# Retiming of the third token block's load, row-norm, turn and store steps within the first large-product group

A Trainium2 kernel in Tile, reviewed for correctness before it was run.

## The reference

~~~python
import math
import jax, jax.numpy as jnp
from jax import lax
import numpy as np
D_MODEL = 2048
BATCH = 1
SEQ = 1024
DEPTH = 1
DEC_BATCH = 1
DEC_SEQ = 512
PAST_LEN = 128
N_MEM = 256
DIL_PAIRS = ((128, 1), (512, 4), (2048, 16))
N_DIL = 3
A_HEADS = 4
A_HD = 128
A_WIDTH = A_HEADS * A_HD
B_HEADS = 8
Q_LORA = 512
KV_LORA = 512
D_NOPE = 128
D_ROPE = 64
D_V = 128
B_WIDTH = B_HEADS * D_V
ROPE_BASE = 10000.0
Q_BLOCK = 128
C_HEADS = 4
C_HD = 128
C_WIDTH = C_HEADS * C_HD
D_MIX = A_WIDTH + B_WIDTH + C_WIDTH
N_BUCKETS = 32
MAX_DISTANCE = 1024
EPS = 1e-6
NEG = -1e30
IN_SIZES = (N_DIL * A_WIDTH, A_WIDTH, A_WIDTH, A_WIDTH,
            Q_LORA, KV_LORA, D_ROPE, B_WIDTH,
            C_WIDTH, C_WIDTH)
D_IN = sum(IN_SIZES)
kernel_name = 'hybrid_dilated_mla_memory_encoder'
def rmsnorm(x, g):
    xf = x.astype(jnp.float32)
    y = xf * lax.rsqrt(jnp.mean(xf * xf, axis=-1, keepdims=True) + EPS)
    return (y * g.astype(jnp.float32)).astype(x.dtype)
def t5_bucket(rel):
    nb = N_BUCKETS // 2
    max_exact = nb // 2
    bucket = jnp.where(rel > 0, nb, 0)
    n = jnp.abs(rel)
    nf = jnp.maximum(n, 1).astype(jnp.float32)
    large = max_exact + (jnp.log(nf / max_exact) / math.log(MAX_DISTANCE / max_exact)
                         * (nb - max_exact)).astype(jnp.int32)
    large = jnp.minimum(large, nb - 1)
    return bucket + jnp.where(n < max_exact, n, large)
def dilated_attention(q, k, v, bias_table, window, dil):
    Bn, S, H, E = q.shape
    blk = window // (2 * dil)
    L = S // dil
    nb = -(-L // blk)
    Lp = nb * blk
    def to_res(t):
        return t.reshape(Bn, L, dil, H, E).transpose(0, 2, 1, 3, 4)
    qr = jnp.pad(to_res(q), ((0, 0), (0, 0), (0, Lp - L), (0, 0), (0, 0))).reshape(Bn, dil, nb, blk, H, E)
    def windows(t):
        tp = jnp.pad(to_res(t), ((0, 0), (0, 0), (blk, Lp - L + blk), (0, 0), (0, 0)))
        tp = tp.reshape(Bn, dil, nb + 2, blk, H, E)
        return jnp.concatenate([tp[:, :, 0:nb], tp[:, :, 1:nb + 1], tp[:, :, 2:nb + 2]], axis=3)
    kw, vw = windows(k), windows(v)
    qi = jnp.arange(blk)[:, None]
    kj = jnp.arange(3 * blk)[None, :]
    rel = kj - blk - qi
    bias = bias_table.astype(jnp.float32)[t5_bucket(rel * dil)].transpose(2, 0, 1)
    key_l = jnp.arange(nb)[:, None] * blk - blk + kj
    valid = (jnp.abs(rel)[None] <= blk) & ((key_l >= 0) & (key_l < L))[:, None, :]
    s = jnp.einsum('bdnqhe,bdnkhe->bdnhqk', qr, kw, preferred_element_type=jnp.float32) * (E ** -0.5)
    s = jnp.where(valid[None, None, :, None], s + bias[None, None, None], NEG)
    m = jnp.max(s, axis=-1, keepdims=True)
    p = jnp.exp(s - m)
    den = jnp.sum(p, axis=-1, keepdims=True)
    o = jnp.einsum('bdnhqk,bdnkhe->bdnqhe', (p / den).astype(v.dtype), vw)
    lse = (m + jnp.log(den))[..., 0].swapaxes(3, 4)
    def from_res(t):
        t = t.reshape(Bn, dil, Lp, *t.shape[4:])[:, :, :L]
        return t.swapaxes(1, 2).reshape(Bn, S, *t.shape[3:])
    return from_res(o), from_res(lse)
def apply_rope(t):
    S = t.shape[1]
    inv = ROPE_BASE ** (-jnp.arange(0, D_ROPE, 2, dtype=jnp.float32) / D_ROPE)
    ang = jnp.arange(S, dtype=jnp.float32)[:, None] * inv[None, :]
    shape = (1, S) + (1,) * (t.ndim - 3) + (D_ROPE // 2,)
    cos, sin = jnp.cos(ang).reshape(shape), jnp.sin(ang).reshape(shape)
    tf = t.astype(jnp.float32)
    t1, t2 = tf[..., :D_ROPE // 2], tf[..., D_ROPE // 2:]
    return jnp.concatenate([t1 * cos - t2 * sin, t1 * sin + t2 * cos], axis=-1).astype(t.dtype)
def mla_attention(q_nope, q_rope, k_nope, k_rope, v):
    Bn, S, H, _ = q_nope.shape
    nq = S // Q_BLOCK
    scale = (D_NOPE + D_ROPE) ** -0.5
    def blocks(t):
        return t.reshape(Bn, nq, Q_BLOCK, *t.shape[2:]).swapaxes(0, 1)
    def one_block(args):
        qn, qr = args
        s = (jnp.einsum('bqhe,bkhe->bhqk', qn, k_nope, preferred_element_type=jnp.float32)
             + jnp.einsum('bqhe,bke->bhqk', qr, k_rope, preferred_element_type=jnp.float32)) * scale
        p = jax.nn.softmax(s, axis=-1)
        return jnp.einsum('bhqk,bkhe->bqhe', p.astype(v.dtype), v)
    o = lax.map(one_block, (blocks(q_nope), blocks(q_rope)))
    return o.swapaxes(0, 1).reshape(Bn, S, H, D_V)
def memory_attention(q, mem, mem_gain, w_mem_kv):
    Bn, S = q.shape[:2]
    M = mem.shape[1]
    mkv = (rmsnorm(mem, mem_gain) @ w_mem_kv).reshape(Bn, M, 2, C_HEADS, C_HD)
    mk, mv = mkv[:, :, 0], mkv[:, :, 1]
    s = jnp.einsum('bshe,bmhe->bhsm', q, mk, preferred_element_type=jnp.float32) * (C_HD ** -0.5)
    p = jax.nn.softmax(s, axis=-1)
    return jnp.einsum('bhsm,bmhe->bshe', p.astype(mv.dtype), mv).reshape(Bn, S, C_WIDTH)
def hybrid_layer(x, mem, pre_gain, w_in, q_gain, w_uq, kv_gain, w_ukv, mem_gain, w_mem_kv,
                 w_out, post_gain, rel_bias):
    Bn, S, _ = x.shape
    h = rmsnorm(x, pre_gain)
    offsets = [int(v) for v in np.cumsum(IN_SIZES)[:-1]]
    a_q, a_k, a_v, a_g, b_cq, b_ckv, b_kr, b_g, c_q, c_g = jnp.split(h @ w_in, offsets, axis=-1)
    qa = a_q.reshape(Bn, S, N_DIL, A_HEADS, A_HD)
    ka = a_k.reshape(Bn, S, A_HEADS, A_HD)
    va = a_v.reshape(Bn, S, A_HEADS, A_HD)
    outs, lses = [], []
    for g, (win, dil) in enumerate(DIL_PAIRS):
        o, l = dilated_attention(qa[:, :, g], ka, va, rel_bias[:, g * A_HEADS:(g + 1) * A_HEADS], win, dil)
        outs.append(o)
        lses.append(l)
    alpha = jax.nn.softmax(jnp.stack(lses, axis=0), axis=0)
    oa = jnp.einsum('gbsh,gbshe->bshe', alpha, jnp.stack(outs, axis=0).astype(jnp.float32))
    ya = oa.reshape(Bn, S, A_WIDTH).astype(x.dtype) * jax.nn.silu(a_g)
    qb = (rmsnorm(b_cq, q_gain) @ w_uq).reshape(Bn, S, B_HEADS, D_NOPE + D_ROPE)
    q_nope, q_rope = qb[..., :D_NOPE], apply_rope(qb[..., D_NOPE:])
    kvb = (rmsnorm(b_ckv, kv_gain) @ w_ukv).reshape(Bn, S, B_HEADS, D_NOPE + D_V)
    k_nope, vb = kvb[..., :D_NOPE], kvb[..., D_NOPE:]
    k_rope = apply_rope(b_kr)
    yb = mla_attention(q_nope, q_rope, k_nope, k_rope, vb).reshape(Bn, S, B_WIDTH) * jax.nn.silu(b_g)
    yc = memory_attention(c_q.reshape(Bn, S, C_HEADS, C_HD), mem, mem_gain, w_mem_kv) * jax.nn.silu(c_g)
    y = jnp.concatenate([ya, yb, yc], axis=-1) @ w_out
    return x + rmsnorm(y, post_gain)
def setup_inputs(seed: int = 0) -> dict:
    key = jax.random.key(seed)
    ks = jax.random.split(key, 16)
    def w(k, shape, fan_in):
        return jax.random.normal(k, shape, jnp.float32) * (fan_in ** -0.5)
    def gain(k, dim):
        return 1.0 + 0.01 * jax.random.normal(k, (DEPTH, dim), jnp.float32)
    return {
        'x_prompt': jax.random.normal(ks[0], (BATCH, SEQ, D_MODEL), jnp.float32),
        'x_sample': jax.random.normal(ks[1], (DEC_BATCH, DEC_SEQ, D_MODEL), jnp.float32),
        'mem_prompt': jax.random.normal(ks[2], (BATCH, N_MEM, D_MODEL), jnp.float32),
        'mem_sample': jax.random.normal(ks[3], (DEC_BATCH, N_MEM, D_MODEL), jnp.float32),
        'pre_gain': gain(ks[4], D_MODEL),
        'w_in': w(ks[5], (DEPTH, D_MODEL, D_IN), D_MODEL),
        'q_gain': gain(ks[6], Q_LORA),
        'w_uq': w(ks[7], (DEPTH, Q_LORA, B_HEADS * (D_NOPE + D_ROPE)), Q_LORA),
        'kv_gain': gain(ks[8], KV_LORA),
        'w_ukv': w(ks[9], (DEPTH, KV_LORA, B_HEADS * (D_NOPE + D_V)), KV_LORA),
        'mem_gain': gain(ks[10], D_MODEL),
        'w_mem_kv': w(ks[11], (DEPTH, D_MODEL, 2 * C_WIDTH), D_MODEL),
        'w_out': w(ks[12], (DEPTH, D_MIX, D_MODEL), D_MIX),
        'post_gain': gain(ks[13], D_MODEL),
        'rel_bias': 0.5 * jax.random.normal(ks[14], (N_BUCKETS, N_DIL * A_HEADS), jnp.float32),
    }
def reference(x_prompt, x_sample, mem_prompt, mem_sample, pre_gain, w_in, q_gain, w_uq, kv_gain, w_ukv,
              mem_gain, w_mem_kv, w_out, post_gain, rel_bias):
    def trunk(x, mem):
        for l in range(DEPTH):
            x = hybrid_layer(x, mem, pre_gain[l], w_in[l], q_gain[l], w_uq[l], kv_gain[l], w_ukv[l],
                             mem_gain[l], w_mem_kv[l], w_out[l], post_gain[l], rel_bias)
        return x
    y_prompt = trunk(x_prompt, mem_prompt)
    y_sample = trunk(x_sample, mem_sample)
    return (y_prompt, y_sample)
_drawn_inputs = setup_inputs
def setup_inputs(seed=0):
    import zlib
    import numpy as np
    out = dict(_drawn_inputs(seed))
    spreads = {}
    factors = {'pre_gain': 4.446, 'q_gain': 8.0, 'kv_gain': 8.0, 'mem_gain': 8.0, 'post_gain': 7.833}
    for name, (base, spread) in spreads.items():
        noise = np.random.default_rng([zlib.crc32(name.encode()), seed]).standard_normal(out[name].shape)
        drawn = base * np.exp(spread * noise) if base else spread * noise
        out[name] = __import__('jax').numpy.asarray(drawn.astype(out[name].dtype))
    for name, factor in factors.items():
        out[name] = (out[name] * factor).astype(out[name].dtype)
    return out
~~~

## The kernel before

This version read memory that it had not written, or went out of bounds:

~~~text
RuntimeError: Attempt to read data for sbuf tensor ss_8231 (id: 1098) accessed memory that's potentially conflicting with
  - ss_5339 (line 266, id: 708)
~~~

Parts that the change does not touch are left out, as marked.

~~~python
from contextlib import ExitStack
import numpy as np
import concourse.bass as bass
import concourse.tile as tile
from concourse import mybir
from concourse.masks import make_identity
from concourse._compat import with_exitstack
F32 = mybir.dt.float32
F32R = mybir.dt.float32r
AF = mybir.ActivationFunctionType
ALU = mybir.AluOpType
AX = mybir.AxisListType
IN_ORDER = {mybir.EngineType.PE, mybir.EngineType.Activation, mybir.EngineType.DVE, mybir.EngineType.Pool,
            mybir.EngineType.SP}
PSUM = bass.MemoryType.PSUM
DRAM = bass.MemoryType.DRAM
P = 128
D = 2048
NC_D = D // P
T_P, T_S = 1024, 512
NT = T_P + T_S
N_MEM = 256
EPS = 1e-6
A_SCALE = 128 ** -0.5
B_SCALE = 192 ** -0.5
N_B = 32
DILS = (1, 4, 16)
U_LEN = 384
MASKED = 1e30
REQS = ((0, T_P), (T_P, T_S))
C_AQ, C_AK, C_AV, C_AG = 0, 1536, 2048, 2560
C_CQ, C_CKV, C_KR, C_BG = 3072, 3584, 4096, 4160
C_XQ, C_XG = 5184, 5696
def shape_constants():
# ... lines 35 to 47 left out
    rope = np.stack([np.tile(cos, (4, 1)), np.concatenate([-sin, sin, -sin, sin])])
# ... lines 49 to 59 left out
def hybrid_layer(ctx: ExitStack, tc: tile.TileContext, x_prompt, x_sample, mem_prompt, mem_sample,
# ... lines 61 to 66 left out
    consts = ctx.enter_context(tc.tile_pool(name="consts", bufs=1))
    dram = ctx.enter_context(tc.tile_pool(name="scratch", bufs=1, space=DRAM))
    def pool(**kw):
        return tc.tile_pool(reuse_waits="tile", **kw)
    def scratch(name, shape):
        return dram.tile(list(shape), F32, name=name)
# ... lines 73 to 91 left out
    WO = [[scratch(f"wo{n}{cb}", (P, 8 * 512)) for n in range(4)] for cb in range(2)]
    biasT = [scratch(f"biasT{i}", (P, 4, w)) for i, w in enumerate((256, 256, P, P))]
    u_rows = [scratch(f"u{g}", (4, U_LEN)) for g in range(3)]
    ident = consts.tile([P, P], F32, name="ident")
    make_identity(nc, ident)
    eps = consts.tile([P, 1], F32, name="eps")
    nc.vector.memset(eps, EPS)
    warm = consts.tile([P, 1], F32, name="warm")
    nc.scalar.activation(warm, eps, AF.Copy, scale=2.0)
    def gain_columns(name, g, n):
        t = consts.tile([P, n], F32, name=name)
# ... lines 103 to 113 left out
    with ExitStack() as ph:
# ... lines 115 to 121 left out
        LEAD = 4
        steps, before, after = [], Timeline(), Timeline()
        def ring(name, *shape):
            return rp.tile([P] + list(shape), F32, tag="ring", name=name)
        def product_bank():
            return ps_m.tile([P, 512], F32, tag="m", name="m")
        def turn_bank():
            return ps_t.tile([P, 512], F32, tag="t", name="t")
        def stage():
            return sp.tile([P, 512], F32, tag="st", name="st")
        def store_parts(out, st, i):
            H = ep.tile([P, 512], F32R, tag="junk" + "vs"[i % 2], name="H")
# ... lines 134 to 137 left out
        def split_weights(shape, src, scale=1.0, engine=nc.vector):
            H = op.tile([P] + shape, F32R, tag="H", name="wH")
            L = op.tile([P] + shape, F32R, tag="L", name="wL")
# ... lines 141 to 147 left out
        def row_squares(x, parts, ss):
            for i, k, engine in parts:
                junk = ep.tile([P, 512], F32, tag="junk" + engine, name="junk")
# ... lines 151 to 165 left out
        OPS = ("A11", "A12", "S3", "S2", "A22", "S1", "S4")
        MI = 13
        MP = (4,30)
        gains = {}
        mem = {"ss": ep.tile([P, 4, 4], F32, name="mss"), "rc": ep.tile([P, 4], F32, name="mrc")}
# ... lines 171 to 188 left out
        def mem_turn(c):
            k = c // 4
            if c % 4 == 0:
                mem["h", k] = [ap[mem_tags[k]].tile([P, 4, 512], F32R, tag=mem_tags[k] + x, name="m" + x) for x in "HL"]
            H, L = (t[:, c % 4, :] for t in mem["h", k])
# ... lines 194 to 203 left out
        def mem_rows():
            mem["rr"] = as_rows(mem["rc"], 4, ep.tile([P, 512], F32, tag="sq", name="mrr"))
# ... lines 206 to 231 left out
        def load_other_gains():
# ... lines 233 to 235 left out
            gains["ones"] = ep.tile([P, 2], F32, name="ones")
# ... lines 237 to 256 left out
        QUARTERS = (("A11", "A12"), ("A21", "A22"))
# ... lines 258 to 263 left out
        def x_squares(b, t, k, i):
            if (b, t) not in ss:
                ss[b, t] = ep.tile([P, 2, 4], F32, tag="ss", name="ss", bufs=2)
            row_squares(X[b, t, k], [(i, 0, "s"), (i, 1, "v")], lambda i, j: ss[b, t][:, i, 2 * k + j:2 * k + j + 1])
        def x_inverse(b, t):
            rc[b, t] = ep.tile([P, 2], F32, tag="rc", name="rc", bufs=2)
            inverse_rms(rc[b, t], ss[b, t])
        def x_spread(b, t):
            rows[b, t] = as_rows(rc[b, t], 2, stage() if b == 1 else ep.tile([P, 512], F32, tag="T3", name="rr", bufs=2))
# ... lines 273 to 287 left out
        def place_first(n):
            tag = {"A11": "A22H", "A12": "A22L"}.get(n)
            return ap["A22"].tile([P, 8, 256], F32, tag=tag, name="h") if tag else place_ring(n)
        def place_ring(n):
            return ring("h", 8, 256)
        SUMS = {"S3": ("A11", "A21", -1), "S1": ("A21", "A22", 1), "S2": ("A22", "S3", -1), "S4": ("A12", "S2", -1)}
# ... lines 294 to 303 left out
        def split_operand(b, n, i):
            if i == 0:
                A[b, n] = tuple(ap[n].tile([P, 8, 256], F32R, tag=n + x, name=n + x) for x in "HL")
            H, L = (t[:, 4 * i:4 * i + 4, :] for t in A[b, n])
# ... lines 308 to 310 left out
        SUMS_W = {}
        def pair(b, col, dest, finish, scale=1.0):
# ... lines 313 to 320 left out
            def t3(i):
                T3[i] = ep.tile([P, 4, P], F32, tag="T3", name="T3", bufs=2)
# ... lines 323 to 407 left out
        def key_rope(b):
# ... lines 409 to 415 left out
            def prep(j, i):
                W = op.tile([P, 4, P], F32R, tag="H", name="rW")
# ... lines 418 to 422 left out
            def run(j, i):
                if j == i == 0:
                    K["acc"] = product_bank()
                W = parts.pop((j, i))
                for t, n in (((0, "A11"), (1, "S1")), ((0, "A12"),), ((1, "A22"),))[j]:
                    a = K["acc"][:, 256 * t:256 * t + 256]
                    hH, hL = A[b, n]
                    for c in range(4):
                        first, last = j == t == i == c == 0, (j, i, c) == (1 + t, 1, 3)
                        nc.tensor.matmul(a, lhsT=W[:, c, :], rhs=hH[:, 4 * i + c, :], start=first, stop=last,
                                         skip_group_check=True)
                        nc.tensor.matmul(a[:64], lhsT=W[:, c, :64], rhs=hL[:, 4 * i + c, :], start=False, stop=last,
                                         skip_group_check=True)
            def leave():
                low, st = stage()[:64], stage()[:64]
# ... lines 438 to 446 left out
        CR, SQ = {}, {}
# ... lines 448 to 458 left out
        def low_rank_square(kind, s, first):
            if first:
                SQ[kind] = ep.tile([P, 512], F32, tag="sq", name="sq")
                nc.scalar.activation(SQ[kind], s, AF.Square)
            else:
                s2 = ep.tile([P, 512], F32, tag="junks", name="s2")
                nc.scalar.activation(s2, s, AF.Square)
                nc.vector.tensor_add(SQ[kind], SQ[kind], s2)
        def low_rank_sums(kind):
            pc = turn_bank()
            for t in range(4):
                nc.tensor.matmul(pc[:, 2 * t:2 * t + 2], lhsT=SQ[kind][:, P * t:P * t + P], rhs=gains["ones"], start=True,
                                 stop=True)
            SQ[kind] = ep.tile([P, 4, 2], F32, tag="col", name="col", bufs=2)
            nc.scalar.activation(SQ[kind], pc[:, :8].rearrange("p (a b) -> p a b", b=2), AF.Sqrt, bias=eps, scale=1.0 / 512)
# ... lines 474 to 483 left out
        SLOT = (("A11", "A12"), ("S3", "S2"), ("A22", "S1"))
        hY = {n: scratch(f"hy{n}", (P, 8 * 512)) for n in ("S1", "S3", "S4")}
        krp = scratch("krp", (64, 512))
        PARTS, Y = {}, {}
# ... lines 488 to 501 left out
        def big_split(n, slot, i):
            tag = SLOT[slot][i]
            A["y", n, i] = H, L = tuple(ap[tag].tile([P, 4, 512], F32R, tag=tag + x, name=n + x) for x in "HL")
# ... lines 505 to 507 left out
        def big_part(name):
            return ep.tile([P, 512], F32, tag="T3", name=name, bufs=2)
# ... lines 510 to 608 left out
        def big_low_rank(kind, u):
            row = lambda n: slice(P * (2 * u + n), P * (2 * u + n) + P)
            def dest(b, n):
                if (b, n) == (1, 0):
                    return None
                if u == 0 and n == 1 and ("y", kind, b) not in CR:
                    CR["y", kind, b] = CR[kind] = ap["S4"].tile([P, 4, 512], F32, tag="S4" + ("H" if kind == "q" else "L"),
# ... lines 616 to 629 left out
        def big_key_rope(group):
# ... lines 631 to 638 left out
            def prep(j, i):
                W = op.tile([P, 4, P], F32R, tag="H", name="rW")
# ... lines 641 to 645 left out
            def run(j, n, i):
# ... lines 647 to 649 left out
                W = parts.pop((j, i))
                hH, hL = A["y", n, i]
                for c in range(4):
                    nc.tensor.matmul(K["acc"], lhsT=W[:, c, :], rhs=hH[:, c, :], start=first and c == 0,
                                     stop=last and c == 3, skip_group_check=True)
                    nc.tensor.matmul(K["acc"][:64], lhsT=W[:, c, :64], rhs=hL[:, c, :], start=False,
                                     stop=last and c == 3, skip_group_check=True)
            def leave():
                low, st = stage()[:64], stage()[:64]
# ... lines 659 to 671 left out
        BT = {}
        def bias_fetch():
            t = ring("brow", D)
            BT["fl"] = ep.tile([P, P], F32, name="fl")
# ... lines 676 to 679 left out
        def bias_rows(g):
            ub = BT["ub"]
            pu = turn_bank()
            nc.tensor.matmul(pu[:4, :130], lhsT=BT["rb"][:, 4 * g:4 * g + 4], rhs=BT["oh"][:, 130 * g:130 * g + 130],
                             start=True, stop=True)
            nc.vector.memset(ub, MASKED)
            nc.vector.tensor_copy(ub[:, 127:256], pu[:4, :129])
            nc.sync.dma_start(u_rows[g], ub)
        def hankel(g, off, parts, w):
            u = u_rows[g]
            return bass.AP(tensor=u.tensor, offset=u.offset + off, ap=[[1, parts], [U_LEN, 4], [1, w]])
        kinds = ((0, P, 256), (1, P, 256), (2, 64, P), (2, 32, P))
        def bias_load(k):
            g, blk, w = kinds[k]
            t = ring("hk", 2, 4, 256)
            BT[k] = t
            hk = t[:, 0]
            if blk == P:
                nc.sync.dma_start(hk, hankel(g, 0, P, 256))
            else:
                nc.vector.memset(hk[:, :, :P], MASKED)
                for i in range(P // blk):
                    q0 = P - blk - blk * i
                    nc.sync.dma_start(hk[q0:q0 + blk, :, blk * i:blk * i + blk], hankel(2, 192 - blk, blk, blk))
        def bias_turn(k, h):
            w = kinds[k][2]
            pb = turn_bank()
            nc.tensor.matmul(pb[:, :w], lhsT=BT["fl"], rhs=BT[k][:, 0, h, :w], start=True, stop=True)
            nc.vector.tensor_copy(BT[k][:, 1, h, :w], pb[:, :w])
            if h == 3:
                nc.sync.dma_start(biasT[k], BT[k][:, 1, :, :w])
        def out_load(cb, c):
            WOT[cb, c] = t = ring("wo", 2, 1024)
            for k in range(2):
                r = 1024 * k + P * c
                nc.sync.dma_start(t[:, k, :], w_out[r:r + P, 1024 * cb:1024 * cb + 1024])
            if c % 4 == 0:
                WOT[cb, "t3"] = ring("wo3", 4, 512)
        def out_sums(cb, c, i):
            lo, hi = slice(0, 512), slice(512, 1024)
            t, t3 = WOT[cb, c], WOT[cb, "t3"][:, c % 4, :]
            sub = nc.gpsimd.tensor_sub
            if i == 0:
                sub(t3, t[:, 1, hi], t[:, 0, hi])
            elif i == 1:
                sub(t[:, 0, lo], t[:, 0, hi], t[:, 0, lo])
            elif i == 2:
                sub(t[:, 0, hi], t[:, 1, hi], t[:, 0, lo])
            else:
                sub(t[:, 1, lo], t[:, 1, lo], t[:, 0, hi])
        def out_store(cb, c):
            t = WOT.pop((cb, c))
            for n, src in ((0, t[:, 0, :512]), (1, t[:, 0, 512:]), (3, t[:, 1, :512])):
                nc.sync.dma_start(WO[cb][n][:, 512 * c:512 * c + 512], src)
            if c % 4 == 3:
                nc.sync.dma_start(WO[cb][2][:, 512 * c - 1536:512 * c + 512], WOT[cb, "t3"].rearrange("p c n -> p (c n)"))
        WOT = {}
        AT={"A11": 2, "A12": 4, "S3": 6, "S2": 8, "A22": 13, "S1": 15, "S4": 17}
        def quarters(b, at, place, kept):
            for t in range(2):
                load, squares, inverse, turn, pace = at[t]
                for k in range(2):
                    before.put(load, x_load, b, t, k)
                    for i in range(2):
                        before.put(squares + pace * (2 * k + i) // 4, x_squares, b, t, k, i)
                before.put(inverse, x_inverse, b, t)
                before.put(turn - (2 if kept else 1), x_spread, b, t)
                for k in range(2):
                    for c in range(0, 8, 2):
                        before.put(turn + pace * (8 * k + c) // 8, x_turn, b, t, k, c, place)
                    if kept:
                        before.put(turn + pace * (k + 1), h_store, b, QUARTERS[t][k], QUARTERS[t][k])
        def operands(b, t0, splits):
            for n in splits:
                for i in range(2):
                    before.put(t0 + splits[n] + i, split_operand, b, n, i)
        def sums(b, t0, at, places, pace):
            for n in at:
                for i in range(2):
                    before.put(t0 + at[n] + pace * i, combine, b, n, places[n], i, nc.vector)
        quarters(0, ((8, 10, 12, 15, 2), (10, 13, 15, 18, 2)), place_first, False)
        sums(0, 0, {"S3": 22, "S1": 24, "S2": 25, "S4": 27}, {"S3": "A11", "S1": "A21", "S2": "A11", "S4": "A12"},
             1)
        operands(0, 0, {"A11": 19, "A12": 20, "S3": 23, "S2": 26, "S1": 28, "S4": 32, "A22": 35})
        plain = lambda n: stage()
        start = len(steps)
        for u in range(2):
            pair(0, C_CQ + 256 * u, *low_rank(0, "q", u))
            if u == 0:
                key_rope(0)
        for u in range(2):
            pair(0, C_CKV + 256 * u, *low_rank(0, "kv", u))
        rest = []
        for c, n, scale, out, kind in ((C_AQ, 6, -A_SCALE, qaT, "copy"), (C_XQ, 2, A_SCALE, xqT, "parts"), (C_AV, 2, 1.0, None, ""),
                                       (C_AG, 2, 1.0, agT, "silu"), (C_BG, 4, 1.0, bgT, "silu"), (C_XG, 2, 1.0, xgT, "silu"),
                                       (C_AK, 2, 1.0, kaT, "copy")):
            for u in range(n):
                col = c + 256 * u
                if out is None:
                    pair(0, col, plain, store_tokens(0, 256 * u), scale)
                    rest.append((col, *big_tokens(256 * u), scale))
                else:
                    ends = [store(out[2 * u:2 * u + 2], b, kind) for b in range(3)]
                    pair(0, col, plain, ends[0], scale)
                    rest.append((col, None, lambda b, n, st, ends=ends: ends[b](n, st), scale))
        end = len(steps)
        s = start + 6 + 14 * 5
        before.put(s, bias_fetch)
        for g in range(3):
            before.put(s + 7 + 2 * g, bias_rows, g)
        for k in range(4):
            before.put(s + 14 + 14 * k, bias_load, k)
            for h in range(4):
                before.put(s + 20 + 14 * k + h, bias_turn, k, h)
        quarters(1, [(s, s + 5, s + 9, s + 14, 6) for s in (end - 10 * 14, end - 6 * 14)], place_ring, True)
        for n, slot, i, load, split in (("A11", 0, 0, 17, 11), ("A11", 0, 1, 15, 8), ("A12", 1, 0, 12, 5), ("A12", 1, 1, 10, 2)):
            before.put(end - load, big_load, n, i)
            before.put(end - split, big_split, n, slot, i)
        groups = []
        for g in range(3):
            groups.append(len(steps))
            for k, u in enumerate((0, 1, 0, 1)):
                kind = ("q", "kv")[k // 2]
                big_pair(g, (C_CQ, C_CKV)[k // 2] + 256 * u, *big_low_rank(kind, u), 1.0)
                if k == 0:
                    big_key_rope(g)
            for a in rest:
                big_pair(g, *a)
        g0, g1, g2 = groups
        quarters(2, [(s, s + 4, s + 7, s + 10, 8) for s in (g0 + 6, g0 + 28)], place_ring, True)
        for i in range(2):
            s = g0 + 54 + 16 * i
            for n in ("A11", "A21", "A22", "A12"):
                before.put(s + 3 * (n == "A12"), big_load, n, i)
            before.put(s + 3, big_sum, "S3", "A11", "A21", "A11", i)
            before.put(s + 4, big_store, "S3", i)
            before.put(s + 5, big_sum, "S1", "A21", "A22", "A21", i, 1)
            before.put(s + 6, big_store, "S1", i)
            before.put(s + 7, big_sum, "S2", "A22", "S3", "A22", i)
            before.put(s + 9, big_sum, "S4", "A12", "S2", "A12", i)
            before.put(s + 10, big_split, "S2", 2, i)
            before.put(s + 11, big_store, "S4", i)
        for g, n, slot, i, load, split in ((g1, "S1", 0, 0, 10, 3), (g1, "S1", 0, 1, 9, 2), (g1, "S4", 1, 0, 7, 1), (g1, "S4", 1, 1, 5, -1),
                                           (g2, "S3", 2, 0, 11, 5), (g2, "S3", 2, 1, 10, 4), (g2, "A22", 0, 0, 8, 2), (g2, "A22", 0, 1, 6, 0)):
            before.put(g - load, big_load, n, i)
            before.put(g - split, big_split, n, slot, i)
        for i in range(16):
            s = g1 + 8 + 8 * i
            before.put(s, out_load, i // 8, i % 8)
            for k in range(4):
                before.put(s + 3 + k, out_sums, i // 8, i % 8, k)
            before.put(s + 7, out_store, i // 8, i % 8)
        n_steps, ready = len(steps), 0
        with tc.manual_schedule(engines=IN_ORDER):
            for t in range(-LEAD, n_steps):
                now[0] = t
                before.run(t)
                while ready < min(n_steps, t + (2 if t < 20 else LEAD) + 1):
                    steps[ready][0]()
                    ready += 1
                if t >= 0:
                    steps[t][1]()
                after.run(t)
        now[0] = n_steps
        last_leave = lambda rest=before, at=n_steps: rest.run(at)
    with ExitStack() as ph:
        lp = ph.enter_context(pool(name="lp", bufs=3))
        cp = ph.enter_context(pool(name="cp", bufs=3))
        vp = ph.enter_context(pool(name="vp", bufs=3))
        tp = ph.enter_context(pool(name="tp", bufs=2))
        qp = ph.enter_context(pool(name="qp", bufs=1))
        def bank():
            return ps.tile([P, 512], F32, tag="acc", name="acc")
        CN = {}
        def halves(t):
            return t[:, 0], t[:, 1]
        def fetch_c(kind, s):
            CN[kind, s] = []
            for c in range(0, 4, 2):
                raw = lp.tile([P, 2, 512], F32, tag="craw", name="craw", bufs=2)
                nc.sync.dma_start(raw, cT[kind][P * c:P * c + 2 * P, 512 * s:512 * s + 512].rearrange(
                    "(c p) t -> p c t", p=P))
                CN[kind, s].append(raw)
        def split_c(kind, s, engine):
            H, L = halves(cp.tile([P, 2, 4, 512], F32R, tag="c", name="c"))
            for i, raw in enumerate(CN[kind, s]):
                c = slice(2 * i, 2 * i + 2)
                nc.scalar.copy(H[:, c, :], raw)
                engine.tensor_sub(L[:, c, :], raw, f(H[:, c, :]))
            CN[kind, s] = (H, L)
        W, RAW = {}, {}
        def fetch(key, src):
            raw = lp.tile([P, 4, P], F32, tag="sraw", name="sraw")
            if isinstance(src, tuple):
                for i, s in enumerate(src):
                    nc.sync.dma_start(raw[:, :, 64 * i:64 * i + 64], s)
            else:
                nc.sync.dma_start(raw, src)
            RAW[key] = raw
        def split_w(key):
            H = lp.tile([P, 4, P], F32R, tag="sH", name="sH", bufs=2)
            L = lp.tile([P, 4, P], F32R, tag="sL", name="sL", bufs=2)
            nc.scalar.copy(H, RAW[key])
            nc.vector.tensor_sub(L, RAW[key], f(H))
            W[key] = (H, L)
        def up_block(kind, key, s, out, scale):
            wH, wL = W[key]
            H, L = CN[kind, s]
            a = bank()
            for c in range(4):
                for i, (wt, ht) in enumerate(((wH, H), (wH, L), (wL, H))):
                    nc.tensor.matmul(a, lhsT=wt[:, c, :], rhs=ht[:, c, :], start=(c == 0 and i == 0),
                                     stop=(c == 3 and i == 2))
            def leave_rotated():
                x = vp.tile([P, 2, 512], F32, tag="vH", name="qrx", bufs=3)
                nc.vector.tensor_scalar(x[:, 0, :], a, scale, None, op0=ALU.mult)
                for i in range(4):
                    j = i + 1 - 2 * (i % 2)
                    nc.sync.dma_start(x[32 * i:32 * i + 32, 1, :], x[32 * j:32 * j + 32, 0, :])
                rotated.append((x, out, s))
            def leave():
                if key[0] == "qr":
                    return leave_rotated()
                st = sp.tile([P, 512], F32, tag="st", name="lst", bufs=2)
                if scale is None:
                    nc.vector.tensor_copy(st, a)
                else:
                    nc.vector.tensor_scalar(st, a, scale, None, op0=ALU.mult)
                nc.sync.dma_start(out[:, 512 * s:512 * s + 512], st)
            return leave
        rotated, TB, KR = [], [], {}
        def load_tables():
            for p0 in (0, 512):
                TB.append(tp.tile([P, 2, 512], F32, tag="vL", name="qrt", bufs=2))
                nc.sync.dma_start(TB[-1], rope_tab[:, :, p0:p0 + 512].rearrange("a p t -> p a t"))
        def finish_rotated(x, out, s):
            nc.vector.tensor_mul(x, x, TB[s % 2])
            st = sp.tile([P, 512], F32, tag="st", name="qrst", bufs=2)
            nc.vector.tensor_add(st, x[:, 0, :], x[:, 1, :])
            nc.sync.dma_start(out[:, 512 * s:512 * s + 512], st)
        def key_rope_fetch(s):
            x = vp.tile([P, 2, 512], F32, tag="vH", name="krx", bufs=3)
            src = krT[:, 512 * s:512 * s + 512]
            for p in (0, 64):
                nc.sync.dma_start(x[p:p + 64, 0, :], src)
                for i in (0, 32):
                    nc.sync.dma_start(x[p + i:p + i + 32, 1, :], src[32 - i:64 - i, :])
            KR[s] = x
        def key_rope(s):
            x = KR.pop(s)
            nc.vector.tensor_mul(x, x, TB[s % 2])
            nc.vector.tensor_add(x[:, 0, :], x[:, 0, :], x[:, 1, :])
            H = f32r(x[:, 1, :])
# ... lines 933 to 936 left out
        def v_fetch(g):
            for c in range(0, 4, 2):
                raw = lp.tile([P, 2, 256], F32, tag="sraw", name="vraw")
# ... lines 940 to 944 left out
        def v_split(g):
            H = vp.tile([P, 4, 256], F32R, tag="vH", name="vH", bufs=3)
            L = tp.tile([P, 4, 256], F32R, tag="vL", name="vL", bufs=2)
# ... lines 948 to 951 left out
        def v_block(g, t):
            wH, wL = W["v", g]
            H, L = CN["kv", t // 4]
# ... lines 955 to 961 left out
            def leave():
                st = sp.tile([P, 2, 256], F32, tag="st", name="lstv", bufs=2)
# ... lines 964 to 979 left out
        SC = (3,1)
# ... lines 981 to 1002 left out
        def load_bias(key):
            nB[key] = qp.tile([P, 4, biasT[key].shape[2]], F32, name=f"nB{key}")
# ... lines 1005 to 1009 left out
        def dil_plan(r, g):
            T = REQS[r][1]
            d = DILS[g]
            L = T // d
# ... lines 1014 to 1030 left out
        QK, PR, ST = {}, {}, {}
        def dil_load(r, h):
            t0, T = REQS[r]
            def natural(src, tag, bufs):
                t = qp.tile([P, T_P], F32, tag=tag, name=tag, bufs=bufs)[:, :T]
                nc.gpsimd.dma_start(t, src[:, t0:t0 + T])
                return t
            def by_residue(t, g, tag):
                o = qp.tile([P, T_P], F32, tag=tag, name=tag)[:, :T]
# ... lines 1040 to 1047 left out
        def stats(r, h):
            if (r, h // 2) not in ST:
                ST[r, h // 2] = {n: ap_.tile([P, 3, 8, 2], F32, tag=n, name=n, bufs=2) for n in ("nm", "den")}
            return ST[r, h // 2]
        def dil_scores(r, h, g, i):
# ... lines 1053 to 1057 left out
            L = REQS[r][1] // d
# ... lines 1059 to 1061 left out
            else:
                qs = q[g][:, q0:q0 + P]
            nc.tensor.matmul(sc[:, :n], lhsT=qs, rhs=k[g][:, k0:k0 + n], start=True, stop=True)
            bias = nB[g if g < 2 else 2 + r][:, h, b0:b1]
            pt = ap_.tile([P, (256, 192, 128)[g]], F32, tag=f"dp{g}", name="dp", bufs=16)
# ... lines 1067 to 1072 left out
        def res_view(t, g, r, i0):
            d = DILS[g]
            L = REQS[r][1] // d
# ... lines 1076 to 1080 left out
        def merge_logs(r, pair):
# ... lines 1082 to 1084 left out
            ls = ap_.tile([P, 3, 8, 2], F32, tag="ls", name="ls")[:, :, :n, :]
# ... lines 1086 to 1089 left out
        def merge_rows(r, pair):
            T = REQS[r][1]
# ... lines 1092 to 1094 left out
            rows = qp.tile([P, T_P], F32, tag="rows", name="rows")[:, :T]
# ... lines 1096 to 1103 left out
        def merge_weights(r, pair):
            T = REQS[r][1]
# ... lines 1106 to 1109 left out
            al = ap_.tile([P, 24, 3, 2], F32, tag="al", name="al")[:, :w]
            M = ap_.tile([P, 24, 2], F32, tag="am", name="am")[:, :w]
            for j in range(3):
                p = slice(32 * j, 32 * j + 2)
                pc = bank()
                for g in range(3):
                    L = T // DILS[g]
# ... lines 1117 to 1136 left out
            cf = ap_.tile([P, 3, 8, 2], F32, tag="cf", name="cf", bufs=2)[:, :, :n, :]
# ... lines 1138 to 1141 left out
        VT = {}
        def dil_v(r, h, g):
            t0, T = REQS[r]
            d = DILS[g]
            L = T // d
            v = ap_.tile([P, (9, 12, 8)[g], P], F32, tag=f"dv{g}", name="dv")
# ... lines 1148 to 1166 left out
        OUT, ACC, XP, GT = {}, {}, {}, {}
# ... lines 1168 to 1171 left out
        def tile_turn(r, h, g, i):
# ... lines 1173 to 1175 left out
            sT = ap_.tile([P, 256], F32, tag="dpt", name="dpt", bufs=4)
# ... lines 1177 to 1186 left out
        def tile_sum(r, h, g, i, n, key, last):
            ks = dil_plan(r, g)[i][1]
            t0, T = REQS[r]
            if n == 0:
                ACC[key] = bank()
                if key[2:] == ("near", 0):
                    GT[r, h] = ap_.tile([P, T_P], F32, tag="dg", name="dg")[:, :T]
# ... lines 1194 to 1200 left out
            for j, (k0, m, vc) in enumerate(ks):
                nc.tensor.matmul(out, lhsT=VT[r, h, g][:m, vc, :], rhs=sT[:m, P * j:P * j + P],
                                 start=(n == 0 and j == 0), stop=(g > 0 and j == len(ks) - 1), skip_group_check=True)
            if not last:
                return
            if key[2] == "near":
                s = key[3]
                if s == 0:
                    OUT[r, h] = ap_.tile([P, T_P], F32, tag="dy", name="dy", bufs=2)[:, :T]
# ... lines 1210 to 1291 left out
    with ExitStack() as ph:
# ... lines 1293 to 1296 left out
        def bank(tag, bufs=1):
            return ps_b.tile([P, 512], F32, tag=tag, name=tag, bufs=bufs)
        KS, HD, RW = {}, {}, {}
        def fetch_key_rope(r, queue=nc.sync):
            t0, T = REQS[r]
            KS[r] = kp.tile([P, T], F32R, tag=f"ks{r}", name="ks", bufs=1)
            queue.dma_start(f(KS[r]), ksT[:, t0:t0 + T])
        def fetch(r, h, n, queue=nc.sync):
            t0, T = REQS[r]
            c = slice(t0, t0 + T)
            raw = kp.tile([P, T_P], F32, tag="raw", name="hraw", bufs=6)[:, :T]
# ... lines 1308 to 1316 left out
        def split(r, h, n, engine=nc.gpsimd):
            T = REQS[r][1]
            x = RW.pop((r, h, n))
            H = parts[n].tile([P, T_P], F32R, tag="H", name=n + "H")[:, :T]
            L = parts[n].tile([P, T_P], F32R, tag="L", name=n + "L")[:, :T]
# ... lines 1322 to 1324 left out
        PT, NM, HALF = {}, {}, {}
# ... lines 1326 to 1331 left out
        def scores(r, h, qb, qt):
# ... lines 1333 to 1335 left out
            S = ps_s.tile([P, 1024], F32, tag="s", name="s")
# ... lines 1337 to 1342 left out
            nm = bp.tile([P, 2], F32, tag="nm", name="nm", bufs=8)
            nc.vector.tensor_reduce(nm[:, 0:1], S[:, :T], axis=AX.X, op=ALU.max, negate=True)
            return S, nm
        def exps(u, S, nm):
            T = REQS[u[0]][1]
            pt = half("p", u[0], u[3], lambda: bp.tile([P, T_P], F32, tag="p", name="p", bufs=9))
# ... lines 1349 to 1355 left out
        def turn(u, kc):
# ... lines 1357 to 1359 left out
            H = bp.tile([P, 512], F32R, tag="pH", name="pH", bufs=4)
            nc.scalar.copy(H, pp)
            return pp, H
        def rest(pp, H):
            L = bp.tile([P, 512], F32R, tag="pL", name="pL", bufs=4)
            nc.vector.tensor_sub(L, pp, f(H))
            return H, L
        O = {}
        def weigh(u, kc, H, L):
# ... lines 1369 to 1378 left out
            if kc == n - 1:
                def leave():
                    c = slice(t0 + 512 * qb, t0 + 512 * qb + 512)
                    y = sp.tile([P, 512], F32, tag="y", name="y")
# ... lines 1383 to 1385 left out
        GT = {}
        def fetch_gate(u):
            r, h, qb = u
            c = slice(REQS[r][0] + 512 * qb, REQS[r][0] + 512 * qb + 512)
            GT[u] = sp.tile([P, 512], F32, tag="g", name="g", bufs=3)
            nc.sync.dma_start(GT[u], bgT[h][:, c])
        XM = {}
        def mem_fetch(r, h, qb):
            t0 = REQS[r][0] + 512 * qb
            q = xc.tile([P, 2, 512], F32R, tag="xq", name="xq")
            nc.sync.dma_start(f(q), xqT[h][:, t0:t0 + 512].rearrange("(a p) t -> p a t", p=P))
            XM[r, h, qb, "q"] = q
            if qb == 0:
                k = xc.tile([P, 2, N_MEM], F32R, tag="xk", name="xk")
                nc.sync.dma_start(f(k), mkT[h][:, N_MEM * r:N_MEM * r + N_MEM].rearrange("(a p) t -> p a t", p=P))
                XM[r, h, "k"] = k
        def mem_values(r, h):
            v = xc.tile([P, 2, 2, P], F32R, tag="xv", name="xv")
# ... lines 1404 to 1407 left out
        def mem_scores(r, h, qb, qt):
            q, k = XM[r, h, qb, "q"], XM[r, h, "k"]
            S = bank("x")
            for i, (x, y) in enumerate(((0, 0), (0, 1), (1, 0))):
                nc.tensor.matmul(S[:, :N_MEM], lhsT=q[:, x, P * qt:P * qt + P], rhs=k[:, y], start=(i == 0), stop=(i == 2))
            nm = xc.tile([P, 2], F32, tag="xnm", name="xnm", bufs=8)
            pt = xc.tile([P, N_MEM], F32, tag="xp", name="xp", bufs=8)
            nc.vector.tensor_reduce(nm[:, 0:1], S[:, :N_MEM], axis=AX.X, op=ALU.max, negate=True)
            nc.scalar.activation(pt, S[:, :N_MEM], AF.Exp, bias=nm[:, 0:1], scale=1.0, accum_out=nm[:, 1:2])
            XM[r, h, qb, qt] = pt
# ... lines 1418 to 1422 left out
        def mem_gates(r, h, qb):
            c = slice(REQS[r][0] + 512 * qb, REQS[r][0] + 512 * qb + 512)
            mem_gate[r, h, qb] = xc.tile([P, 512], F32, tag="xg", name="xg")
            nc.sync.dma_start(mem_gate[r, h, qb], xgT[h][:, c])
        def mem_turn(r, h, qb, kc):
# ... lines 1428 to 1430 left out
            s = xc.tile([P, 2, 512], F32R, tag="xs", name="xs")
# ... lines 1432 to 1434 left out
        def mem_out(r, h, qb):
# ... lines 1436 to 1443 left out
            y = xc.tile([P, 512], F32, tag="xy", name="xy")
# ... lines 1445 to 1461 left out
        AT = ((-4, 1, 3, 5, 7), (-4, 0, 1, 2, 4))
# ... lines 1463 to 1530 left out
    with ExitStack() as ph:
# ... lines 1532 to 1537 left out
        LEAD, HT, NQ = 2, 768, 6
        before, after = Timeline(), Timeline()
        A, RAW, WR, WS, BK, AT_, Z = {}, {}, {}, {}, {}, {}, {}
        S2 = gp.tile([P, 2 * NQ, 4], F32, name="zss")
        INV = gp.tile([P, 2 * NQ], F32, name="zinv")
        rooted = gp.tile([P, 2 * NQ], F32, name="zroot")
        part = {n: [scratch(f"z{n}{cb}", (HT, 512)) for cb in range(2)] for n in "aUW"}
        s2_raw = scratch("s2raw", (8 * P, HT))
        def y_load(n, c):
            t, k = {"A11": (0, 0), "A12": (0, 1), "A21": (1, 0), "A22": (1, 1)}[n]
            i = 8 * k + c
            RAW[n, c] = yp.tile([P, HT], F32, tag="y", name="y")
# ... lines 1550 to 1554 left out
        def y_split(n, slot, c, engine=nc.vector):
            A[n, c] = slots[slot].tile([P, 2, HT], F32R, tag=f"s{slot}{c}", name=n)
            H, L = A[n, c][:, 0], A[n, c][:, 1]
# ... lines 1558 to 1561 left out
        def s2_load(c):
            RAW["S2", c] = yp.tile([P, HT], F32, tag="y", name="y")
# ... lines 1564 to 1570 left out
        def w_load(s):
            j, cb, c = order[s]
            WR[s] = (wp if s < n_steps - 8 else zp).tile([P, 512], F32, tag="w" if s < n_steps - 8 else "z", name="w")
            nc.sync.dma_start(WR[s], w_source(j, cb, c))
        def w_split(s):
            j, cb, c = order[s]
            i = s - n_steps + 8
            if i in (0, 1):
                t = slots[1].tile([P, 2, 512], F32R, tag=f"s1{6 + i}", name="wHL")
                t = t[:, 0], t[:, 1]
            elif i in (2, 3, 4):
                t = [yp.tile([P, 512], F32R, tag="y", name="w" + n) for n in "HL"]
            else:
                t = hp.tile([P, 2, 512], F32R, tag="w", name="wHL")
# ... lines 1585 to 1588 left out
        OPS = ("A11", "A12", "S3", "S1", "S2", "A22", "S4")
        FIRST = {0: 0, 1: 0, 2: 2, 3: 4, 4: 4, 5: 2, 6: 4}
        def product(s, q):
            j, cb, c = order[s]
            if c == 0 and FIRST[j] == j:
                BK[q] = ps.tile([P, 512], F32, tag="acc", name="acc")
            y, w = A[OPS[j], c], WS[s]
            t = slice(P * q, P * q + P)
            for x, (a, b) in enumerate(((0, 0), (1, 0), (0, 1))):
                nc.tensor.matmul(BK[q], lhsT=y[:, a, t], rhs=w[b], start=(c == 0 and x == 0 and FIRST[j] == j),
                                 stop=(c == 7 and x == 2), skip_group_check=True)
        def rows_of(t, q):
            t0 = HT * t + P * q
# ... lines 1602 to 1604 left out
        def load_part(n, cb, q):
            if n == "a" or (n, cb) == ("U", 1):
                Z[n, cb, q] = ap_.tile([P, 512], F32, tag=f"a{q}", name="z" + n)
            else:
                if (n, cb) == ("W", 0):
                    Z["row", q] = slots[1].tile([P, 1536], F32, tag=f"s1{q}", name="row")
# ... lines 1611 to 1613 left out
        def load_gain(k):
            g = gp.tile([P, 512], F32, tag="gain", name="gain")
            nc.sync.dma_start(g, bass.AP(tensor=post_gain.tensor, offset=post_gain.offset + 512 * k, ap=[[0, P], [1, 512]]))
            Z["gain", k] = g
        def squares(t, q, k, src):
            junk = gp.tile([P, 512], F32, tag="junk", name="junk")
# ... lines 1620 to 1624 left out
        KEPT = {1: (0, 0), 6: (0, 1), 2: (1, 1), 5: (1, 0)}
        def leave(s, q):
            j, cb, c = order[s]
            if j < 2:
                st = ap_.tile([P, 512], F32, tag=f"a{q}", name="z")
                nc.scalar.copy(st, BK[q])
            else:
                part_in = Z["a" if j in (3, 4, 6) else "W" if j == 2 else "U", cb, q]
                st = part_in if j in KEPT else zp.tile([P, 512], F32, tag="z", name="z")
# ... lines 1634 to 1651 left out
        def first_load(q):
            r = slice(P * q, P * q + P)
            if q % 2:
                n, tiles = 2, [yp.tile([P, 768], F32, tag="y", name="row") for _ in range(4)]
            else:
                n, tiles = 1, [slots[1].tile([P, 1536], F32, tag=f"s1{6 + i}", name="row") for i in range(2)]
# ... lines 1658 to 1664 left out
            rest = zp.tile([P, 512], F32, tag="z", name="rest")
# ... lines 1666 to 1673 left out
        COLS = ((0, 1024, 0), (1536, 2048, 1024))
        def x_load(q):
            Z["x", q] = x = slots[2].tile([P, 1536], F32, tag=f"s2{q}", name="x")
            for a, b, o in COLS:
                nc.sync.dma_start(x[:, o:o + b - a], rows_of(1, q)[0][:, a:b])
        def rest_load(i):
            t = slots[2].tile([P, 3, 512], F32, tag=f"s2{6 + i}", name="rest")
# ... lines 1681 to 1752 left out
        with tc.manual_schedule(engines=IN_ORDER):
# ... lines 1754 to 1776 left out
            for q in range(NQ):
# ... lines 1778 to 1782 left out
                left, own = own, zp.tile([P, 512], F32, tag="z", name="own")
# ... lines 1784 to 1786 left out
_INS = ['x_prompt', 'x_sample', 'mem_prompt', 'mem_sample', 'pre_gain', 'w_in', 'q_gain', 'w_uq', 'kv_gain', 'w_ukv',
        'mem_gain', 'w_mem_kv', 'w_out', 'post_gain', 'rel_bias']
_OUTS = [((1, T_P, D), 'float32'), ((1, T_S, D), 'float32')]
def kernel(**inputs):
# ... lines 1791 to 1798 left out
    for name, a in given:
        arrays[f"in_{name}_dram"] = a
        args.append(nc.dram_tensor(f"in_{name}_dram", a.shape, _mybir.dt.from_np(a.dtype), kind="ExternalInput").ap())
    for i, (shape, dtype) in enumerate(_OUTS):
        dt = _mybir.dt.from_np(np.dtype(dtype))
        args.append(nc.dram_tensor(f"out_{i}_dram", shape, dt, kind="ExternalOutput").ap())
# ... lines 1805 to 1809 left out
~~~

## The change

The third block's x tiles are loaded, squared, reduced to an inverse RMS, turned and stored while the first group of large products runs. The change gives `x_inverse` more distance from the squares, so that all four partial sums of a token quarter exist before the reciprocal root is taken. The spread and the turns move with it, and the loads start two steps earlier to win back part of the delay. The arithmetic is unchanged.

~~~diff
--- before.py
+++ after.py
@@ -805,9 +805,9 @@
                     big_key_rope(g)
             for a in rest:
                 big_pair(g, *a)
         g0, g1, g2 = groups
-        quarters(2, [(s, s + 4, s + 7, s + 10, 8) for s in (g0 + 6, g0 + 28)], place_ring, True)
+        quarters(2, [(s, s + 4, s + 11, s + 14, 8) for s in (g0 + 4, g0 + 26)], place_ring, True)
         for i in range(2):
             s = g0 + 54 + 16 * i
             for n in ("A11", "A21", "A22", "A12"):
                 before.put(s + 3 * (n == "A12"), big_load, n, i)
~~~

## The check

The check is the build for the chip, then a run in the instruction-level simulator with its race detector on. The run must end, and the outputs must be finite and agree with the reference within bounds. The ways it can end:

A. it passes
B. a data race: two accesses to the same memory (SBUF, PSUM or DRAM) that nothing orders, a PSUM bank conflict among them
C. a semaphore race: a wait that different increments can meet, or an increment or clear that is not ordered with a wait and can change what the wait sees
D. deadlock or hang: instructions wait on each other for ever, whether the build finds the cycle, the simulator stops, or the run times out
E. NaN or inf turns up in an output or on the way
F. wrong values: finite, but they differ from the reference by more than the check allows
G. a read of memory that was never written or still holds another tile's data, or an access out of bounds
H. the build refuses the kernel: no space, an operand or instruction that the hardware rules do not allow, or a check of the builder such as low-precision accumulation
I. the chip stops the program with an error

## The review, before the run

Only one call changes, so the review expands `quarters(2, ...)` into step numbers and compares them with everything that uses its results.

**Squares against inverse (`ss`).** `x_squares` is put at `squares + pace * (2 * k + i) // 4`. With pace 8 that is s+4, s+6, s+8 and s+10. The old inverse at s+7 ran before the last two, so it read columns of `ss` that still belonged to an earlier tile, which is the reported error. The inverse is now at s+11, after all four. `ss` and `rc` have two buffers, and the block-1 tiles are finished long before. Safe.

**Inverse, spread, turn.** For the first quarter s = g0+4. Its inverse is at g0+15, its spread at g0+16 (`turn - 2`) and its turns run from g0+18 to g0+32. For the second quarter s = g0+26. Its squares run from g0+30 to g0+36, its inverse is at g0+37, its spread at g0+38 and its turns run from g0+40 to g0+54. The order inside each quarter is right. The two `rr` tiles under tag `T3` live from 16 to 32 and from 38 to 54. They do not overlap, and each is held as long as before.

**Ring slots.** At g0+26 the live tiles include `X[2,0,1]`, the new h tile, the h tile being stored and two new x loads. The store is issued before the tiles that may wait for its slot. At g0+54, `X[2,1,1]` has its last turn before the large loads are issued. One h tile and three loads then need four slots, and four large operands must fit in any case. The size of the ring is not shown, so a small risk of deadlock remains.

**Stores against large loads (DRAM scratch).** This place deserves the least trust. `h_store` is put at `turn + pace * (k + 1)`:

- Second quarter, old: turn = g0+38, so `A21` is stored at g0+46 and `A22` at g0+54.
- Second quarter, new: turn = g0+40, so `A21` is stored at g0+48 and `A22` at g0+56.

The reader did not move. `s = g0 + 54 + 16 * i` with `before.put(s + 3 * (n == "A12"), big_load, n, i)` issues `big_load("A22", 0)` at g0+54. In the old timing store and load shared step g0+54, and the store was put first. Now the load comes two steps before the store.

The bodies of `big_load` and `h_store` are left out, so the mapping has to be inferred. Group g0 consumes large `A11` and `A12`, loaded before `end` when block 2 has not been read. Those must therefore be block 1. Large `A21` and `A22` are then block 2, 512 tokens wide, made of both token quarters. Large `A22` takes the second feature half, which is block 2's `A12` (stored at g0+34) and block 2's `A22` (stored at g0+56).

Nothing repairs this order. The schedule is manual and in order, and dependencies follow the order in which accesses are traced. The load sees no earlier writer, and the later store only waits for the load. That makes it an ordered read of unwritten scratch, not a data race.

Large `A22` with i = 0 therefore brings in unwritten bytes for 256 token columns. They flow through `big_sum` into S1 (`A21`, `A22`), S2 (`A22`, `S3`) and S4 (`A12`, `S2`). The i = 1 load at g0+70 is late enough, and so are the later `A22` reloads before g2.

**Other uses.** `A21` is stored at g0+48 and read at g0+54. Shapes, dtypes, PSUM banks and matmul flags are untouched.

**How it shows.** The root event is a read of DRAM scratch that has never been written. It may be reported as that read, or as the NaN fill reaching a sum or an output, so G and E are close. A pass requires the hidden load to take its data from somewhere else.

Chances: A 0.11, B 0.03, C 0.01, D 0.04, E 0.31, F 0.03, G 0.44, H 0.02, I 0.01.

Forecast: G

## The result

The version produced NaN or inf.

~~~text
NonfiniteError: hA222_195 has 131072 nan elements, 100%
~~~

## The repair

A later version passed the same check. Against the failing version:

~~~diff
--- before.py
+++ after.py
@@ -802,19 +802,19 @@
                 kind = ("q", "kv")[k // 2]
                 big_pair(g, (C_CQ, C_CKV)[k // 2] + 256 * u, *big_low_rank(kind, u), 1.0)
                 if k == 0:
                     big_key_rope(g)
             for a in rest:
                 big_pair(g, *a)
         g0, g1, g2 = groups
         quarters(2, [(s, s + 4, s + 11, s + 14, 8) for s in (g0 + 4, g0 + 26)], place_ring, True)
         for i in range(2):
-            s = g0 + 54 + 16 * i
+            s = g0 + 60 + 16 * i
             for n in ("A11", "A21", "A22", "A12"):
                 before.put(s + 3 * (n == "A12"), big_load, n, i)
             before.put(s + 3, big_sum, "S3", "A11", "A21", "A11", i)
             before.put(s + 4, big_store, "S3", i)
             before.put(s + 5, big_sum, "S1", "A21", "A22", "A21", i, 1)
             before.put(s + 6, big_store, "S1", i)
             before.put(s + 7, big_sum, "S2", "A22", "S3", "A22", i)
             before.put(s + 9, big_sum, "S4", "A12", "S2", "A12", i)
             before.put(s + 10, big_split, "S2", 2, i)
~~~

## Why

**The fault.** The new `quarters(2, ...)` line moves a write of DRAM scratch past the read that uses it. In `quarters`, each store is put at `turn + pace * (k + 1)`. The second token quarter now has s = g0 + 26, so its turn is g0 + 40 and its pace is 8. `QUARTERS[1]` is `("A21", "A22")`, so `A21` is stored at g0 + 48 and `A22` at g0 + 56.

The reader stayed where it was. With `s = g0 + 54 + 16 * i` and `before.put(s + 3 * (n == "A12"), big_load, n, i)`, the first `A22` load is issued at g0 + 54, two steps before the store.

The first quarter is not affected. Its turn is g0 + 18, and its stores fall at g0 + 26 and g0 + 34. `A21` at g0 + 48 is also early enough, so block 2's `A22` is the only one of the four stores behind its reader.

**How the message comes about.** The main loop issues the steps in order, under `tc.manual_schedule(engines=IN_ORDER)`. When the load is traced, the scratch has no earlier writer, so no write of the scratch makes the load wait. The store comes later in program order and can only be ordered behind the load. The simulator fills unwritten memory with NaN, so the load meets nothing else.

The numbers fit. The name `hA222_195` reads as the stored form of `A22` for block 2. The count, 131072, is 128 × 4 × 256: one half of an operand of shape `[P, 8, 256]`, which matches a load with i = 0. "100%" fits none of those elements having been written. The line that names the scratch and the bodies of `h_store` and `big_load` are left out, so this mapping is inferred, but no other store of block 2 is late.

**Before the change.** The second quarter had s = g0 + 28 and turn g0 + 38, so the `A22` store and the load shared step g0 + 54. The store was put first. That version stopped on the early read of `ss`, and its run does not show whether this order within one step held.

**The repair.** The only changed line is `s = g0 + 60 + 16 * i`. The `A22` load for i = 0 moves to g0 + 60, four steps after the store at g0 + 56. The load is then traced after a writer and depends on it. This is a cure: the data exists before it is read, and no check is silenced.

The sums, stores and split in the same loop use the same s. They move with the loads and keep their distances. For i = 1 the first loads move from g0 + 70 to g0 + 76, which this fault did not need.

**What is not settled.** The least sufficient shift is unknown. A start of g0 + 56 would restore the shared step and one of g0 + 57 would put the load strictly later; both are not run. It is also not shown whether the extra steps matter for ring slots or `T3` buffers, which the large sums may share with the turn phase.

## On a chip

By the order of the code the load would do harm on a chip too: it would fetch whatever bytes the scratch held, and the sums built from `A22` would in general be wrong, perhaps without any error. This rests on the code alone; no chip run is shown.

## The review in hindsight

The review found the cause and chose another letter. The deciding step was to expand the stores into numbers and set them against the reader that had not moved: "`A22` at g0+56" against "issues `big_load("A22", 0)` at g0+54". It also saw that the later store would only wait for the load, which rightly ruled out a race.

The slip came in naming the report: "The root event is a read of DRAM scratch that has never been written", and from there G at 0.44 over E at 0.31. It leaned towards such a read being refused as a bad access. The earlier message was about an SBUF tensor whose bytes conflicted with another tile. Here the memory was F32 DRAM scratch with no earlier tile involved, and what such never-written scratch shows in the simulator is its NaN fill. That points to a non-finite report at the first use. The review mentioned the fill, but gave it second place.

## What to carry to other kernels

When a producer's steps are moved in a hand-timed schedule, compute the step of its last write and compare it with the first read of every consumer, including those whose lines did not change. Treat a store and a load that share a step as having no margin: any delay of the store puts the load first. A load issued before its store gets no dependency on it, so it reads whatever the scratch held before; in the run above that was unwritten memory, reported as NaN in the scratch tensor, not as a race.
